# A change to a kernel

A Trainium2 kernel in Tile for eight cores. Each change is traced through the code before it is run; then its result is given, and at the end why.

## The inputs

From the reference program:

~~~python
D_MODEL = 1024
BATCH = 1
SEQ = 256
DEPTH = 1
DEC_BATCH = 1
DEC_SEQ = 1024
PAST_LEN = 128
N_ATT_HEADS = 16
N_KV_GROUPS = 4
ATT_HEAD_DIM = D_MODEL // N_ATT_HEADS
ATT_WIDTH = N_ATT_HEADS * ATT_HEAD_DIM
KV_WIDTH = N_KV_GROUPS * ATT_HEAD_DIM
WINDOW = 128
BLOCK = 128
N_MLSTM_HEADS = 4
MLSTM_WIDTH = D_MODEL
MLSTM_HEAD_DIM = MLSTM_WIDTH // N_MLSTM_HEADS
CHUNK = 128
FORGET_BIAS = 3.0
D_FF = 2816
CONV_WIDTH = 3
EPS = 1e-6
SPLIT_SIZES = (ATT_WIDTH, KV_WIDTH, KV_WIDTH,
               MLSTM_WIDTH, MLSTM_WIDTH, MLSTM_WIDTH, MLSTM_WIDTH,
               2 * N_MLSTM_HEADS, 2 * N_MLSTM_HEADS, 2 * D_MODEL)
IN_WIDTH = int(sum(SPLIT_SIZES))
SPLIT_POINTS = tuple(int(c) for c in np.cumsum(SPLIT_SIZES)[:-1])
kernel_name = "hybrid_bidir_mlstm_swa_encoder"
F32 = jnp.float32
_drawn_inputs = setup_float32
def setup_float32(seed: int = 0) -> dict:
    key = jax.random.key(0)
    ks = jax.random.split(key, 20)
    nrm = lambda k, shape, s: jax.random.normal(k, shape, F32) * s
    gain = lambda k, n: 1.0 + nrm(k, (DEPTH, n), 0.05)
    return {
        "x_prompt": nrm(ks[0], (BATCH, SEQ, D_MODEL), 1.0),
        "x_sample": nrm(ks[1], (DEC_BATCH, DEC_SEQ, D_MODEL), 1.0),
        "pre_mix_norm": gain(ks[2], D_MODEL),
        "w_in": nrm(ks[3], (DEPTH, D_MODEL, IN_WIDTH), D_MODEL ** -0.5),
        "b_in": nrm(ks[4], (DEPTH, IN_WIDTH), 0.02),
        "attn_sink": nrm(ks[5], (DEPTH, N_ATT_HEADS), 0.5),
        "mlstm_norm": gain(ks[6], MLSTM_WIDTH),
        "w_att_branch": nrm(ks[7], (DEPTH, ATT_WIDTH, D_MODEL), ATT_WIDTH ** -0.5),
        "w_mlstm_branch": nrm(ks[8], (DEPTH, MLSTM_WIDTH, D_MODEL), MLSTM_WIDTH ** -0.5),
        "w_out": nrm(ks[9], (DEPTH, D_MODEL, D_MODEL), D_MODEL ** -0.5),
        "post_mix_norm": gain(ks[10], D_MODEL),
        "pre_ffn_norm": gain(ks[11], D_MODEL),
        "w_ffn_up": nrm(ks[12], (DEPTH, D_MODEL, 2 * D_FF), D_MODEL ** -0.5),
        "ffn_conv_w": nrm(ks[13], (DEPTH, CONV_WIDTH, D_FF), CONV_WIDTH ** -0.5),
        "ffn_conv_b": nrm(ks[14], (DEPTH, D_FF), 0.02),
        "w_ffn_down": nrm(ks[15], (DEPTH, D_FF, D_MODEL), D_FF ** -0.5),
        "post_ffn_norm": gain(ks[16], D_MODEL),
    }
def setup_float32(seed=0):
    import zlib
    import numpy as np
    out = dict(_drawn_inputs(seed))
    spreads = {}
    factors = {'attn_sink': 7.523, 'ffn_conv_b': 4.97}
    for name, (base, spread) in spreads.items():
        noise = np.random.default_rng([zlib.crc32(name.encode()), seed]).standard_normal(out[name].shape)
        drawn = base * np.exp(spread * noise) if base else spread * noise
        out[name] = __import__('jax').numpy.asarray(drawn.astype(out[name].dtype))
    for name, factor in factors.items():
        out[name] = (out[name] * factor).astype(out[name].dtype)
    return out
def setup_inputs():
    return {k: jnp.asarray(v).astype(jnp.bfloat16) for k, v in setup_float32(0).items()}
~~~

## The kernel

This version passes the check below. Parts that the changes do not touch are left out, as marked.

~~~python
import numpy as np
import ml_dtypes
import concourse.bass as bass
from concourse import mybir
from concourse.replica_groups import get_cc_xor_peer_info, get_hbm_peer
BF = mybir.dt.bfloat16
F32 = mybir.dt.float32
ACTF = mybir.ActivationFunctionType
ALU = mybir.AluOpType
AX = mybir.AxisListType
EPS = 1e-6
BIG = 1e30
D, FF = 1024, 2816
O_AQ, O_AK, O_AV, O_MQ, O_MK, O_MV, O_MO, O_IF, O_G = 0, 1024, 1280, 1536, 2560, 3584, 4608, 5632, 5648
def input_shard_spec():
    return {}
def _consts():
    p = np.arange(128)
    eye = np.eye(128)
    ij = np.concatenate([eye, eye[:, ::-1]], axis=1).astype(ml_dtypes.bfloat16)
    dist = np.full((128, 4, 128), BIG)
    q, k = p[:, None], p[None, :]
    dist[:, 0] = np.where(k >= q, 128 + q - k, BIG)
    dist[:, 1] = np.abs(q - k)
    dist[:, 2] = np.where(q >= k, 128 + k - q, BIG)
    dist[:, 3] = np.where(q + k >= 127, 255 - q - k, BIG)
    s, t = p[:, None], p[None, :]
    cb = np.zeros((128, 1024))
    cb[:, 0:512] = dist.reshape(128, 512)
    cb[:, 512:640] = s <= t
    cb[:, 640:768] = s >= t
    cb[:, 768:896] = np.where(s > t, BIG, 0)
    cb[:, 896:1024] = np.where(s < t, BIG, 0)
    oh = np.zeros((5, 5, 128))
    for c in range(5):
        oh[c, c] = 1.0
    tab = np.zeros((8, 8))
    slopes = 2.0 ** (-8.0 * np.arange(1, 17) / 16)
    for r in range(8):
        tab[r, 0:4] = slopes[(r // 2) * 4:(r // 2) * 4 + 4]
        tab[r, 4] = r > 0
        tab[r, 5] = r == 7
    bf = ml_dtypes.bfloat16
    return ij, cb.astype(bf), oh.reshape(5, 640).astype(bf), tab.astype(np.float32)
def kernel(tc, ins, outs):
    from contextlib import ExitStack
    nc = tc.nc
    G8 = [list(range(8))]
    pid = nc.partition_id()
    a = pid % 2
    b = pid // 2
    W = {k: ins[k] for k in ins}
    xp, xs = W["x_prompt"][0], W["x_sample"][0]
    w_in, b_in = W["w_in"][0], W["b_in"][0]
    ij_np, cb_np, oh_np, tab_np = _consts()
    ij_d = nc.inline_tensor(ij_np, name="ij_c")
    cb_d = nc.inline_tensor(cb_np, name="cb_c")
    oh_d = nc.inline_tensor(oh_np, name="oh_c")
    tab_d = nc.inline_tensor(tab_np, name="tab_c")
    with ExitStack() as es:
        pool = es.enter_context(tc.sbuf_pool(name="pool", bufs=1))
        wk = es.enter_context(tc.sbuf_pool(name="wk", bufs=2))
        ring1 = es.enter_context(tc.sbuf_pool(name="ring1", bufs=5))
        esP, esA, esM = ExitStack(), ExitStack(), ExitStack()
        ps = esP.enter_context(tc.psum_pool(name="ps", bufs=1))
        pa = esA.enter_context(tc.sbuf_pool(name="pa", bufs=1, reuse_waits="tile"))
        def T(shape, dt=BF, name=None):
            return pool.tile(shape, dt, name=name)
        def TA(shape, dt=BF, name=None):
            return pa.tile(shape, dt, name=name)
        def pmm():
            return ps.tile([128, 512], F32, name="mm", tag="mm", bufs=2)
        def psc():
            return ps.tile([128, 512], F32, name="sc", tag="sc", bufs=2)
        def ptr():
            return ps.tile([128, 1024], BF, name="tr", tag="tr", bufs=2)
        def pacc():
            return ps.tile([128, 512], F32, name="acc", tag="acc", bufs=2)
        def mm(out, pairs):
            n = len(pairs)
            for i, (l, r) in enumerate(pairs):
                nc.tensor.matmul(out, lhsT=l, rhs=r, start=(i == 0), stop=(i == n - 1))
        def wch(ring=None):
            return (ring or ring1).tile([128, 8, 1024], BF, name="wch", tag="wch")
        r_att = TA([128, 384], BF, "r_att")
        r_k = TA([128, 1280], BF, "r_k")
        r_v = TA([128, 5 * 257], BF, "r_v")
        r_g = T([128, 16], F32, "r_g")
        yrA = T([128, 8, 168], BF, "yrA")
        yrM = T([128, 8, 168], BF, "yrM")
        def wslice(off, mul, n):
            return w_in[:, bass.ds(off + b * mul, n)].rearrange("(k p) c -> p k c", p=128)
        def kp(ap):
            return ap.rearrange("(k p) c -> p k c", p=128)
        wX, wA, wB = wch(), wch(), wch()
        xt = [wX[:, i, :] for i in range(5)]
        wbc = TA([128, 1024], BF, "wbc")
        perm = T([128, 128], BF, "perm")
        epsc = T([128, 1], F32, "epsc")
        nc.vector.memset(epsc[:], EPS)
        onesb = T([128, 128], BF, "onesb")
        nc.vector.memset(onesb[:], 1.0)
        warm0 = T([128, 1], F32, "warm0")
        zer = TA([128, 512], BF, "zer")
        nc.gpsimd.memset(zer[:], 0.0)
        nc.sync.dma_start(out=xt[0], in_=xp[bass.ds(a * 128, 128), :])
        nc.scalar.dma_start(out=wbc[:], in_=W["pre_mix_norm"][0:1, :].to_broadcast([128, 1024]))
        nc.scalar.activation(warm0[:], epsc[:], ACTF.Sqrt)
        nc.sync.dma_start(out=perm[:], in_=ij_d[:, bass.ds(a * 128, 128)])
        nc.sync.dma_start(out=xt[1], in_=xs[bass.ds(a * 7 * 128, 128), :])
        nc.sync.dma_start(out=wA[:, :, 0:256], in_=wslice(O_MV, 256, 256))
        bbc = TA([128, 592], BF, "bbc")
        for off, mul, n, c0 in ((O_MV, 256, 256, 0), (O_AV, 64, 64, 256), (O_MO, 256, 256, 336)):
            nc.gpsimd.dma_start(out=bbc[:, c0:c0 + n], in_=b_in[bass.ds(off + b * mul, n)].unsqueeze(0).to_broadcast([128, n]))
        nc.gpsimd.dma_start(out=bbc[:, 320:336], in_=b_in[O_IF:O_IF + 16].unsqueeze(0).to_broadcast([128, 16]))
        for i in range(1, 4):
            nc.sync.dma_start(out=xt[1 + i], in_=xs[bass.ds((a * (7 - 2 * i) + i) * 128, 128), :])
        ij = T([128, 256], BF, "ij")
        nc.sync.dma_start(out=ij[:], in_=ij_d[:])
        nc.sync.dma_start(out=wA[:, :, 256:320], in_=wslice(O_AV, 64, 64))
        nc.sync.dma_start(out=wA[:, :, 320:336], in_=kp(w_in[:, O_IF:O_IF + 16]))
        nc.sync.dma_start(out=wA[:, :, 336:400], in_=wslice(O_AK, 64, 64))
        nc.sync.dma_start(out=wA[:, :, 464:720], in_=wslice(O_AQ, 256, 256))
        prow = T([9, 128], BF, "prow")
        for off, r0 in ((O_AQ, 0), (O_MQ, 2), (O_MK, 4)):
            nc.sync.dma_start(out=prow[r0:r0 + 2, :], in_=b_in[bass.ds(off + b * 256, 256)].rearrange("(j p) -> j p", p=128))
        nc.sync.dma_start(out=prow[6:7, 0:64], in_=b_in[bass.ds(O_AK + b * 64, 64)].unsqueeze(0))
        nc.sync.dma_start(out=prow[6:7, 64:128], in_=b_in[bass.ds(O_AK + b * 64, 64)].unsqueeze(0))
        nc.sync.dma_start(out=prow[7:9, :], in_=W["mlstm_norm"][0, bass.ds(b * 256, 256)].rearrange("(j p) -> j p", p=128))
        nc.sync.dma_start(out=wB[:, :, 0:256], in_=wslice(O_MK, 256, 256))
        cb = TA([128, 1024], BF, "cb")
        nc.sync.dma_start(out=cb[:], in_=cb_d[:])
        tab = T([128, 8], F32, "tab")
        nc.sync.dma_start(out=tab[:], in_=tab_d[bass.ds(pid, 1), :].to_broadcast([128, 8]))
        sink16 = T([128, 4], BF, "sink16")
        nc.sync.dma_start(out=sink16[:], in_=W["attn_sink"][0:1, bass.ds(b * 4, 4)].to_broadcast([128, 4]))
        nc.sync.dma_start(out=wB[:, :, 256:512], in_=wslice(O_MQ, 256, 256))
        nc.sync.dma_start(out=wA[:, :, 720:976], in_=wslice(O_MO, 256, 256))
        ohb = TA([5, 640], BF, "ohb")
        nc.sync.dma_start(out=ohb[:], in_=oh_d[:])
        xo = [wX[:, 5 + h, :] for h in range(2)]
        S = pid
        S7 = 7 - S
        nc.sync.dma_start(out=xo[0][0:1, :], in_=xp[bass.ds((S * 16 + 255) % 256, 1), :])
        nc.sync.dma_start(out=xo[0][1:18, :], in_=xp[bass.ds(S * 16, 17), :])
        nc.sync.dma_start(out=xo[0][18:19, :], in_=xs[bass.ds((S * 64 + 1023) % 1024, 1), :])
        nc.sync.dma_start(out=xo[0][19:84, :], in_=xs[bass.ds(S * 64, 65), :])
        nc.sync.dma_start(out=xo[1][0:65, :], in_=xs[bass.ds(S7 * 64 + 511, 65), :])
        nc.sync.dma_start(out=xo[1][65:66, :], in_=xs[bass.ds((S7 * 64 + 576) % 1024, 1), :])
        nc.sync.dma_start(out=xo[1][66:83, :], in_=xp[bass.ds(S7 * 16 + 127, 17), :])
        nc.sync.dma_start(out=xo[1][83:84, :], in_=xp[bass.ds((S7 * 16 + 144) % 256, 1), :])
        pst = wX[:, 7, 0:128]
        r0 = 0
        for ap, n in ((b_in[O_G:O_G + 2048], 16), (W["post_mix_norm"][0], 8), (W["pre_ffn_norm"][0], 8), (W["post_ffn_norm"][0], 8),
                      (W["ffn_conv_w"][0].rearrange("t c -> (t c)"), 66), (W["ffn_conv_b"][0], 22)):
            nc.sync.dma_start(out=pst[r0:r0 + n, :], in_=ap.rearrange("(j p) -> j p", p=128))
            r0 += n
        oneb8 = T([128, 128], BF, "oneb8")
        nc.gpsimd.memset(oneb8[:], 1.0 / 128)
        I_f32 = T([128, 128], F32, "I_f32")
        half_c = T([128, 1], F32, "half_c")
        nc.vector.memset(half_c[:], -0.5)
        ones_f = TA([128, 128], F32, "ones_f")
        nc.gpsimd.memset(ones_f[:], 1.0)
        ysA = TA([128, 8, 168], BF, "ysA")
        ysM = TA([128, 8, 168], BF, "ysM")
        nc.gpsimd.memset(ysA[:], 0.0)
        nc.gpsimd.memset(ysM[:], 0.0)
        I_b = ij[:, 0:128]
        J_b = ij[:, 128:256]
        dist = cb[:, 0:512]
        mskU, mskD = cb[:, 768:896], cb[:, 896:1024]
        mL, m7 = tab[:, 4:5], tab[:, 5:6]
        hT = TA([128, 8, 640], BF, "hT")
        ss = T([128, 8], F32, "ss")
        v = TA([128, 5, 257], BF, "v")
        av = TA([128, 5, 64], BF, "av")
        gall = T([128, 5, 16], F32, "gall")
        nc.vector.memset(v[:, :, 256:257], 1.0)
        def rms_rows(x, np_, col, out, act_sqrt=True):
            junk = wk.tile([128, 1024], BF, name="junk", tag="junk", bufs=1)
            nc.scalar.activation(junk[0:np_, :], x, ACTF.Square, accum_out=ss[0:np_, col:col + 1])
            st = wk.tile([128, 2], F32, name="st", tag="st")
            if act_sqrt:
                nc.scalar.activation(st[0:np_, 0:1], ss[0:np_, col:col + 1], ACTF.Sqrt, scale=1.0 / D, bias=epsc[0:np_, :])
                nc.vector.reciprocal(st[0:np_, 1:2], st[0:np_, 0:1])
            else:
                nc.gpsimd.tensor_scalar(st[0:np_, 0:1], ss[0:np_, col:col + 1], 1.0 / D, EPS, op0=ALU.mult, op1=ALU.add)
                nc.gpsimd.tensor_tensor(st[0:np_, 1:2], st[0:np_, 0:1], half_c[0:np_, :], op=ALU.pow)
            nc.vector.scalar_tensor_tensor(out, x, st[0:np_, 1:2], wbc[0:np_, :], op0=ALU.mult, op1=ALU.mult)
        def warm_pe(n, c=512):
            pd = pmm()
            for _ in range(n):
                nc.tensor.matmul(pd[:, 0:c], lhsT=zer[:, 0:128], rhs=zer[:, 0:c], start=True, stop=True)
        hs, sts = {}, {}
        def t_sq(i):
            x = xt[i]
            st = sts[i] = wk.tile([128, 4], F32, name="st", tag="st")
            junk = wk.tile([128, 1024], BF, name="junk", tag="junk", bufs=1)
            if i == 0:
                nc.scalar.activation(junk[:, 0:512], x[:, 0:512], ACTF.Square, accum_out=st[:, 2:3])
                nc.vector.tensor_tensor_reduce(out=junk[:, 512:1024], in0=x[:, 512:1024], in1=x[:, 512:1024], scale=1.0, scalar=0.0,
                                               op0=ALU.mult, op1=ALU.add, accum_out=st[:, 3:4])
                nc.vector.tensor_tensor(ss[:, 0:1], st[:, 2:3], st[:, 3:4], op=ALU.add)
            else:
                nc.scalar.activation(junk[:], x, ACTF.Square, accum_out=ss[:, i:i + 1])
            nc.scalar.activation(st[:, 0:1], ss[:, i:i + 1], ACTF.Sqrt, scale=1.0 / D, bias=epsc[:])
        def t_xw(i, eng):
            hs[i] = wk.tile([128, 1024], BF, name="h", tag="h")
            eng.tensor_tensor(hs[i][:], xt[i], wbc[:], op=ALU.mult)
        def t_h(i):
            st, h = sts[i], hs[i]
            nc.vector.reciprocal(st[:, 1:2], st[:, 0:1])
            pts = []
            for z in range(2):
                zs = slice(z * 512, z * 512 + 512)
                nc.vector.tensor_scalar(h[:, zs], h[:, zs], st[:, 1:2], None, op0=ALU.mult)
                pt = ptr()
                for k in range(4 * z, 4 * z + 4):
                    nc.tensor.transpose(pt[:, (k % 4) * 128:(k % 4 + 1) * 128], h[:, k * 128:(k + 1) * 128], perm[:])
                pts.append(pt[:, 0:512].rearrange("p (k t) -> p k t", k=4))
            hs[i] = pts
        def t_ev(i):
            nc.scalar.copy(hT[:, 0:4, i * 128:(i + 1) * 128], hs[i][0])
            nc.vector.tensor_copy(hT[:, 4:8, i * 128:(i + 1) * 128], hs[i][1])
        pgv = {}
        def t_mv(i):
            pg = pgv[i] = pmm()
            mm(pg[:, 0:256], [(hT[:, k, i * 128:(i + 1) * 128], wA[:, k, 0:256]) for k in range(8)])
        def t_mve(i):
            nc.vector.tensor_tensor(v[:, i, 0:256], pgv[i][:, 0:256], bbc[:, 0:256], op=ALU.add)
        def t_ai(i):
            pg = pgv[10 + i] = psc()
            mm(pg[:, 0:80], [(hT[:, k, i * 128:(i + 1) * 128], wA[:, k, 256:336]) for k in range(8)])
        def t_aie(i):
            pg = pgv[10 + i]
            nc.vector.tensor_tensor(av[:, i, :], pg[:, 0:64], bbc[:, 256:320], op=ALU.add)
            nc.vector.tensor_tensor(gall[:, i, :], pg[:, 64:80], bbc[:, 320:336], op=ALU.add)
        def proj1(dst, w, c, scale, bc, c0, dve=False):
            pg = pmm()
            mm(pg[:, 0:320], [(w[:, k, c:c + 128], hT[:, k, c0:c0 + 320]) for k in range(8)])
            if dve:
                nc.vector.tensor_scalar(dst[:, c0:c0 + 320], pg[:, 0:320], scale, bcol[:, bc:bc + 1], op0=ALU.mult, op1=ALU.add)
            else:
                nc.scalar.activation(dst[:, c0:c0 + 320], pg[:, 0:320], ACTF.Identity, bias=bcol[:, bc:bc + 1], scale=scale)
        kT = TA([128, 2, 640], BF, "kT")
        akT = TA([128, 640], BF, "akT")
        aqT = TA([128, 2, 640], BF, "aqT")
        mqT = TA([128, 2, 640], BF, "mqT")
        og = TA([128, 5, 256], BF, "og")
        bcol = T([128, 9], F32, "bcol")
        mnorm = bcol[:, 7:9]
        def per_core_cols():
            pt = ptr()
            nc.tensor.transpose(pt[:, 0:9], prow[0:9, :], I_b[0:9, 0:9])
            nc.vector.tensor_scalar(bcol[:, 0:2], pt[:, 0:2], -0.125, None, op0=ALU.mult)
            nc.vector.tensor_copy(bcol[:, 2:4], pt[:, 2:4])
            nc.vector.tensor_scalar(bcol[:, 4:6], pt[:, 4:6], 0.0625, None, op0=ALU.mult)
            nc.vector.tensor_copy(bcol[:, 6:7], pt[:, 6:7])
            nc.vector.tensor_scalar(bcol[:, 7:9], pt[:, 7:9], 16.0, None, op0=ALU.mult)
            nc.gpsimd.tensor_copy(wA[:, :, 400:464], wA[:, :, 336:400])
        def p_ak(c0):
            proj1(akT[:], wA, 336, 1.0, 6, c0, c0 > 0)
        def p_aq(j, c0):
            proj1(aqT[:, j, :], wA, 464 + 128 * j, -0.125, j, c0, c0 > 0)
        gsel = T([128, 4, 5], F32, "gsel")
        fx = T([128, 4, 10], F32, "fx")
        lf = T([128, 10], F32, "lf")
        Bc = T([128, 10], F32, "Bc")
        tot = T([128, 10], F32, "tot")
        pre = T([128, 10], F32, "pre")
        u = T([128, 10], F32, "u")
        ur = T([128, 256], F32, "ur")
        scn = T([128, 256], BF, "scn")
        scd = T([128, 128], BF, "scd")
        dg = T([128, 10], F32, "dg")
        bm = T([128, 20], F32, "bm")
        cu = T([128, 10], F32, "cu")
        sg = T([128, 16], F32, "sg")
        def g0():
            for c, e in enumerate((a * 4 + b, (1 - a) * 4 + b, a * 4 + b + 8, (1 - a) * 4 + b + 8)):
                nc.vector.tensor_copy(gsel[:, c, :].unsqueeze(2), gall[:, :, bass.ds(e, 1)])
            nc.vector.tensor_scalar(fx[:, 0, :], gsel[:, 2:4, :].rearrange("p c i -> p (c i)"), 3.0, None, op0=ALU.add)
            nc.scalar.activation(fx[:, 1, :], fx[:, 0, :], ACTF.Abs)
            nc.scalar.activation(fx[:, 2, :], fx[:, 1, :], ACTF.Exp, scale=-1.0)
            nc.scalar.activation(fx[:, 3, :], fx[:, 2, :], ACTF.Ln, bias=1.0)
            nc.vector.scalar_tensor_tensor(lf[:], fx[:, 0, :], 0.0, fx[:, 3, :], op0=ALU.min, op1=ALU.subtract)
            nc.scalar.activation(fx[:, 2, 0:1], fx[:, 3, 0:1], ACTF.Exp)
        E_ = mybir.EngineType
        with tc.manual_schedule(engines={E_.PE, E_.DVE, E_.Activation}):
            warm_pe(8)
            t_sq(0)
            t_xw(0, nc.vector)
            t_sq(1)
            t_h(0)
            t_xw(1, nc.vector)
            t_ev(0)
            t_sq(2)
            t_mv(0)
            t_h(1)
            t_xw(2, nc.vector)
            t_ev(1)
            t_mve(0)
            t_sq(3)
            t_mv(1)
            t_xw(3, nc.gpsimd)
            t_h(2)
            t_ev(2)
            t_mve(1)
            t_sq(4)
            t_mv(2)
            t_ai(0)
            t_ai(1)
            t_xw(4, nc.gpsimd)
            t_h(3)
            t_aie(0)
            t_aie(1)
            t_ev(3)
            t_mve(2)
            per_core_cols()
            p_ak(0)
            t_mv(3)
            t_ai(2)
            t_h(4)
            t_ev(4)
            t_mve(3)
            t_aie(2)
        p_aq(0, 0)
        t_mv(4)
        t_mve(4)
        p_aq(1, 0)
        for i in (3, 4):
            t_ai(i)
            t_aie(i)
        g0()
        p_ak(320)
        nsink = T([128, 4], F32, "nsink")
        nc.gpsimd.tensor_scalar(nsink[:], sink16[:], -1.0, None, op0=ALU.mult)
        Dh = TA([128, 4, 512], F32, "Dh")
        for r in range(4):
            nc.gpsimd.tensor_scalar(Dh[:, r, :], dist, tab[:, r:r + 1], None, op0=ALU.mult)
        cf = TA([128, 384], F32, "cf")
        nc.gpsimd.tensor_copy(cf[:, 0:256], cb[:, 512:768])
        nc.gpsimd.tensor_copy(cf[:, 256:384], ij[:, 128:256])
        nc.gpsimd.tensor_copy(I_f32[:], ij[:, 0:128])
        triU, triD, J_f = cf[:, 0:128], cf[:, 128:256], cf[:, 256:384]
        I_f = I_f32[:]
        s_att = TA([128, 384], BF, "s_att")
        nc.gpsimd.tensor_copy(s_att[:, 0:128], akT[:, 0:128])
        nc.gpsimd.tensor_copy(s_att[:, 128:256], akT[:, 512:640])
        nc.gpsimd.tensor_copy(s_att[:, 256:320], av[:, 0, :])
        nc.gpsimd.tensor_copy(s_att[:, 320:384], av[:, 4, :])
        oR = [None, None]
        esC = ExitStack()
        cc = esC.enter_context(tc.collective(
            replica_groups=G8,
            shared_outs=[r_att[:], r_k[:], r_v[:], r_g[:], yrA[:], yrM[:]],
            sems=6))
        def pair_send(sem, sends):
            for arm in tc.SwitchCoreId([mybir.EngineType.Pool], n=128):
                pr = get_hbm_peer(arm.pa)
                to = dict(pid=pr.peer_pid, routing_id=pr.peer_routing_id, dma_engine_mask=pr.peer_dma_mask)
                for dst, src in sends:
                    cc.remote_dma(dst, src, remote_sem=cc.sems[sem], **to)
            cc.wait_inc(cc.sems[sem], 16 * len(sends), acquire=[d for d, _ in sends])
        p_aq(0, 320)
        p_aq(1, 320)
        def chunk(src3, ring=None):
            t = wch(ring)
            nc.sync.dma_start(out=t[:], in_=src3)
            return t
        wg = [chunk(kp(w_in[:, O_G + 1024 * j:O_G + 1024 * (j + 1)])) for j in range(2)]
        gt = T([128, 16, 168], BF, "gt")
        xTo = T([128, 8, 168], BF, "xTo")
        hTo = T([128, 8, 168], BF, "hTo")
        pcol = T([128, 128], F32, "pcol")
        bgh = T([128, 16], F32, "bgh")
        mA = T([128, 8, 168], BF, "mA")
        def f_mo(i):
            pg = pmm()
            mm(pg[:, 0:256], [(hT[:, k, i * 128:(i + 1) * 128], wA[:, k, 720:976]) for k in range(8)] + [(oneb8[:], bbc[:, 336:592])])
            th = wk.tile([128, 256], F32, name="oth", tag="oth")
            nc.scalar.activation(th[:], pg[:, 0:256], ACTF.Tanh, scale=0.5)
            nc.gpsimd.tensor_scalar(og[:, i, :], th[:], 0.5, 0.5, op0=ALU.mult, op1=ALU.add)
        def f_own(h):
            idm = I_b[0:84, 0:84] if h == 0 else J_b[0:84, 44:128]
            hh = wk.tile([128, 1024], BF, name="hh", tag="h")
            rms_rows(xo[h][0:84, :], 84, 5 + h, hh[0:84, :], act_sqrt=False)
            for src, dst in ((xo[h], xTo), (hh, hTo)):
                pt = ptr()
                for k in range(8):
                    nc.tensor.transpose(pt[:, k * 84:(k + 1) * 84], src[0:84, k * 128:(k + 1) * 128], idm)
                nc.vector.tensor_copy(dst[:, :, h * 84:(h + 1) * 84], pt[:, 0:672].rearrange("p (k t) -> p k t", k=8))
            for c in (h * 84, h * 84 + 18):
                nc.gpsimd.tensor_scalar(xTo[:, :, c:c + 1], xTo[:, :, c:c + 1], mL, None, op0=ALU.mult)
        def f_pst():
            pt = ptr()
            nc.tensor.transpose(pt[:, 0:128], pst, I_b)
            nc.vector.tensor_copy(pcol[:], pt[:, 0:128])
            nc.gpsimd.tensor_scalar(bgh[:], pcol[:, 0:16], 0.5, None, op0=ALU.mult)
        def f_gate(m):
            pg = pmm()
            w = wg[m // 8]
            mm(pg[:, 0:168], [(w[:, k, (m % 8) * 128:(m % 8 + 1) * 128], hTo[:, k, :]) for k in range(8)])
            th = wk.tile([128, 168], BF, name="gth", tag="gth")
            nc.scalar.activation(th[:], pg[:, 0:168], ACTF.Tanh, scale=0.5, bias=bgh[:, m:m + 1])
            nc.gpsimd.tensor_scalar(gt[:, m, :], th[:], 0.5, 0.5, op0=ALU.mult, op1=ALU.add)
        def ymov(yr, kt, h0, h1):
            bb, j = kt // 2, kt % 2
            return yr[:, 2 * bb + h0:2 * bb + h1, j * 84:(j + 1) * 84]
        def f_wa(m):
            pg = pmm()
            mm(pg[:, 0:168].rearrange("p (a c) -> p a c", a=2), [(wts['wa'][:, k, m * 128:(m + 1) * 128], ymov(yrA, k, 0, 2)) for k in range(8)])
            nc.vector.tensor_tensor(mA[:, m, :], pg[:, 0:168], gt[:, m, :], op=ALU.mult)
        def g1():
            pg = pacc()
            nc.tensor.matmul(pg[:, 0:5], lhsT=triU, rhs=lf[:, 0:5], start=True, stop=True)
            nc.tensor.matmul(pg[:, 5:10], lhsT=triD, rhs=lf[:, 5:10], start=True, stop=True)
            nc.tensor.matmul(pg[:, 16:26], lhsT=ones_f[:], rhs=lf[:], start=True, stop=True)
            nc.vector.tensor_copy(tot[:], pg[:, 16:26])
            nc.vector.memset(pre[:], 0.0)
            for i in (2, 3, 4):
                nc.gpsimd.tensor_tensor(pre[:, i:i + 1], pre[:, i - 1:i], tot[:, i - 1:i], op=ALU.add)
            for i in (3, 2, 1):
                nc.vector.tensor_tensor(pre[:, 5 + i:6 + i], pre[:, 6 + i:7 + i], tot[:, 6 + i:7 + i], op=ALU.add)
            nc.vector.tensor_tensor(Bc[:], pg[:, 0:10], pre[:], op=ALU.add)
            nc.vector.tensor_tensor(u[:], gsel[:, 0:2, :].rearrange("p c i -> p (c i)"), Bc[:], op=ALU.subtract)
        def g2():
            pu = pacc()
            nc.tensor.transpose(pu[0:5, 0:128], u[:, 0:5], I_f)
            nc.tensor.transpose(pu[0:5, 128:256], u[:, 5:10], J_f)
            nc.vector.tensor_copy(ur[0:5, :], pu[0:5, 0:256])
            for d in range(2):
                nc.vector.tensor_tensor_scan(scn[0:5, d * 128:(d + 1) * 128], ur[0:5, d * 128:(d + 1) * 128], ur[0:5, d * 128:(d + 1) * 128],
                                             -BIG, op0=ALU.max, op1=ALU.max)
                nc.vector.tensor_scalar(dg[0:5, d * 5:d * 5 + 5], I_f[0:5, 0:5], scn[0:5, d * 128 + 127:d * 128 + 128], None, op0=ALU.mult)
            nc.vector.tensor_copy(scd[0:5, ::-1], scn[0:5, 128:256])
        def g3():
            pb = pacc()
            nc.tensor.matmul(pb[:, 0:10], lhsT=ones_f[0:5, :], rhs=dg[0:5, :], start=True, stop=True)
            nc.tensor.matmul(pb[:, 10:15], lhsT=scn[0:5, 0:128], rhs=I_b[0:5, 0:5], start=True, stop=True)
            nc.tensor.matmul(pb[:, 15:20], lhsT=scd[0:5, :], rhs=I_b[0:5, 0:5], start=True, stop=True)
            nc.vector.tensor_copy(bm[:], pb[:, 0:20])
            nc.vector.memset(cu[:], 0.0)
            nc.vector.memset(sg[:], 0.0)
            for i in (2, 3, 4):
                nc.vector.tensor_tensor(cu[:, i:i + 1], cu[:, i - 1:i], bm[:, i - 1:i], op=ALU.max)
            nc.gpsimd.tensor_copy(sg[:, 0:5], u[:, 0:5])
            nc.gpsimd.tensor_copy(sg[:, 5:6], tot[:, 0:1])
            nc.gpsimd.tensor_tensor(sg[:, 6:7], pre[:, 4:5], tot[:, 4:5], op=ALU.add)
            nc.vector.tensor_tensor(sg[:, 7:8], cu[:, 0:1], bm[:, 0:1], op=ALU.max)
            nc.vector.tensor_tensor(sg[:, 8:9], cu[:, 4:5], bm[:, 4:5], op=ALU.max)
        def f_kx():
            pair_send(1, [(r_k[:], kT[:].rearrange("p j t -> p (j t)")), (r_v[:], v[:].rearrange("p i e -> p (i e)"))])
        def f_gx():
            pair_send(2, [(r_g[:], sg[:])])
        pair_send(0, [(r_att[:], s_att[:])])
        fillers = []
        F = fillers.append
        def fk(j, c0):
            return lambda: proj1(kT[:, j, :], wB, 128 * j, 0.0625, 4 + j, c0, j == 0)
        def fq(j, c0):
            return lambda: proj1(mqT[:, j, :], wB, 256 + 128 * j, 1.0, 2 + j, c0)
        F(fk(0, 0)); F(g1); F(fk(0, 320)); F(fk(1, 0)); F(g2); F(fk(1, 320)); F(f_kx)
        F(fq(0, 0)); F(g3); F(f_gx); F(fq(0, 320)); F(fq(1, 0)); F(fq(1, 320))
        F(f_pst)
        F(lambda: f_own(0))
        F(lambda: f_own(1))
        wts = {}
        F(lambda: wts.update(wa=chunk(kp(W["w_att_branch"][0]))))
        for i in range(5):
            F(lambda i=i: f_mo(i))
        F(lambda: wts.update(wm=chunk(kp(W["w_mlstm_branch"][0])), wo=chunk(kp(W["w_out"][0]))))
        for m in range(16):
            F(lambda m=m: f_gate(m))
        def fill(n):
            for _ in range(n):
                if fillers:
                    fillers.pop(0)()
        pm = esM.enter_context(tc.sbuf_pool(name="pm", bufs=2, reuse_waits="tile"))
        def pm1(shape, dt=BF, name=None):
            return pm.tile(shape, dt, name=name, bufs=1)
        def kb(i0, i1):
            return akT[:, i0 * 128:i1 * 128]
        def avs(i0, i1):
            return [av[:, i, :] for i in range(i0, i1)]
        def segs_of(i):
            if i == 0:
                return [(kb(0, 1), avs(0, 1), 1, 2), (r_att[:, 0:128], [r_att[:, 256:320]], 3, 4)]
            if i == 1:
                return [(kb(1, 3), avs(1, 3), 1, 3)]
            if i < 4:
                return [(kb(i - 1, i + 2), avs(i - 1, i + 2), 0, 3)]
            return [(kb(3, 5), avs(3, 5), 0, 2), (r_att[:, 128:256], [r_att[:, 320:384]], 3, 4)]
        def to_send(ys, yo, i, scale):
            pt = ptr()
            for j in range(2):
                nc.tensor.transpose(pt[:, j * 128:(j + 1) * 128], yo[:, j * 128:(j + 1) * 128], I_b)
            to_send_evac(ys, pt, i, scale)
        def to_send_evac(ys, pt, i, scale, split=False):
            if split:
                s0 = 2 * (i - 1)
                dst = ys[:, s0:s0 + 2, :].rearrange("p s (j c) -> p j s c", j=2)[:, :, :, 19:83]
                src = pt[:, 0:256].rearrange("p (j s t) -> p j s t", j=2, s=2)
                nc.vector.tensor_tensor(dst, src, scale.unsqueeze(2).unsqueeze(3).to_broadcast([128, 2, 2, 64]), op=ALU.mult)
            for j in range(0 if split else 2):
                if i == 0:
                    dst = ys[:, :, j * 84 + 1:j * 84 + 17]
                    src = pt[:, j * 128:(j + 1) * 128].rearrange("p (s t) -> p s t", s=8)
                else:
                    s0 = 2 * (i - 1)
                    dst = ys[:, s0:s0 + 2, j * 84 + 19:j * 84 + 83]
                    src = pt[:, j * 128:(j + 1) * 128].rearrange("p (s t) -> p s t", s=2)
                if scale is None:
                    nc.vector.tensor_copy(dst, src)
                else:
                    nc.scalar.activation(dst, src, ACTF.Copy, scale=scale[:, j:j + 1])
            y4 = ys[:].rearrange("p s (j c) -> p s j c", j=2)
            if i == 0:
                nc.gpsimd.tensor_copy(y4[:, 1:8, :, 0:1], y4[:, 0:7, :, 16:17])
                nc.gpsimd.tensor_copy(y4[:, 0:7, :, 17:18], y4[:, 1:8, :, 1:2])
            else:
                s0 = 2 * (i - 1)
                e = min(s0 + 2, 7)
                eng = nc.vector if split else nc.gpsimd
                eng.tensor_copy(y4[:, s0 + 1:e + 1, :, 18:19], y4[:, s0:e, :, 82:83])
                f0 = max(s0 - 1, 0)
                eng.tensor_copy(y4[:, f0:s0 + 1, :, 83:84], y4[:, f0 + 1:s0 + 2, :, 19:20])
        blk = {}
        def at_s(p):
            i, rp = order[p // 2], p % 2
            if rp == 0:
                blk[i] = dict(nm=pm.tile([128, 4], F32, name="anm", tag="anm", bufs=3), sm=pm.tile([128, 16], F32, name="asm", tag="asm", bufs=3))
            B = blk[i]
            B[rp] = pm.tile([128, 2, 384], BF, name="P", tag="P", bufs=3)
            for rr in range(2):
                r = 2 * rp + rr
                p0 = 64 * rr
                pS = psc()
                sS = pm.tile([128, 384], F32, name="sS", tag="sS", bufs=3)
# ... lines 541 to 558 left out
        def at_t(p):
            i, rp = order[p // 2], p % 2
            B = blk[i]
            nb = sum(len(x[1]) for x in segs_of(i))
            pT = ptr()
            for rr in range(2):
                for j in range(nb):
                    nc.tensor.transpose(pT[:, (rr * nb + j) * 128:(rr * nb + j + 1) * 128], B[rp][:, rr, j * 128:(j + 1) * 128], I_b)
            PT = pm.tile([128, 768], BF, name="PT", tag="PT", bufs=3)
            nc.vector.tensor_copy(PT[:, 0:2 * nb * 128], pT[:, 0:2 * nb * 128])
            B[rp] = PT
        def at_v(p):
            i, rp = order[p // 2], p % 2
            B = blk[i]
# ... lines 573 to 579 left out
            if rp == 1:
# ... lines 581 to 583 left out
                yo = pm.tile([128, 256], BF, name="yo", tag="yo")
# ... lines 585 to 588 left out
        def at_step(p):
            if p < 10:
                at_s(p)
            yield
            if 0 <= p - 1 < 10:
                at_t(p - 1)
            yield
            if 0 <= p - 2 < 10:
                at_v(p - 2)
            if p >= 4 and p % 2 == 0:
                i = order[(p - 4) // 2]
                to_send(ysA, blk[i]["yo"], i, None)
        for p in range(6):
            for _ in at_step(p):
# ... lines 603 to 641 left out
        def scores(ksrc, n0, n1):
            pS = psc()
            mm(pS[:, 0:n1 - n0], [(ksrc(j), mqT[:, j, n0:n1]) for j in range(2)])
            return pS
# ... lines 646 to 650 left out
        def expw():
            return pm.tile([128, 512], BF, name="ew", tag="ew", bufs=3)
# ... lines 653 to 667 left out
        def peer_tile(jb):
            n0, n1 = (0, 128) if jb == 0 else (128, 640)
            pS = scores(lambda j: rk[:, j, jb * 128:(jb + 1) * 128], n0, n1)
            e = expw()
            nc.scalar.activation(e[:, 0:n1 - n0], Gb[:, 1, n0:n1], ACTF.Exp, scale=-1.0, bias=r_g[:, jb:jb + 1])
            nc.vector.tensor_tensor(Apt[:, jb, 0:n1 - n0], pS[:, 0:n1 - n0], e[:, 0:n1 - n0], op=ALU.mult)
# ... lines 674 to 690 left out
        def fin_d(i, mid=None):
            B = fs[i]
            st = B["st"] = pm.tile([128, 8], F32, name="mst", tag="mst", bufs=5)
            dp = ((0, B["pU"]), (1, B["pD"]))
            for d, p_ in dp:
                nc.vector.scalar_tensor_tensor(st[:, 6 + d:7 + d], p_[:, 256:257], -1.0, flo[:, d * 5 + i:d * 5 + i + 1], op0=ALU.mult, op1=ALU.max)
            if mid:
                mid()
            for d, p_ in dp:
                nc.vector.tensor_tensor(st[:, d:d + 1], p_[:, 256:257], st[:, 6 + d:7 + d], op=ALU.max)
        def fin_r(i):
            B = fs[i]
            st = B["st"]
            nc.vector.reciprocal(st[:, 2:4], st[:, 0:2])
            t1 = B["t1"] = pm.tile([128, 256], F32, name="mt1", tag="mt1", bufs=3)
            nc.scalar.activation(t1[:], B["pU"][:, 0:256], ACTF.Copy, scale=st[:, 2:3])
        def fin_s(i):
            B = fs[i]
            st, t1 = B["st"], B["t1"]
            hb = B["hb"] = pm.tile([128, 256], BF, name="mhb", tag="mhb", bufs=4)
# ... lines 711 to 719 left out
        def fin_y(i):
            B = fs[i]
            yo = B["yo"] = pm.tile([128, 256], BF, name="yom", tag="yom", bufs=2)
            nc.vector.tensor_scalar(yo[:], B["hb"][:], B["st"][:, 6:7], None, op0=ALU.mult)
        def fin_c(i, split=False):
            pt = ptr()
            for j in range(2):
                nc.tensor.transpose(pt[:, j * 128:(j + 1) * 128], fs[i]["yo"][:, j * 128:(j + 1) * 128], I_b)
            to_send_evac(ysM, pt, i, mnorm, split)
        def wa_mm(m, pg):
            o = pg[:, (m % 3) * 168:(m % 3 + 1) * 168].rearrange("p (a c) -> p a c", a=2)
            mm(o, [(wts['wa'][:, k, m * 128:(m + 1) * 128], ymov(yrA, k, 0, 2)) for k in range(8)])
        def wa_ev(m0, pg, n):
            nc.vector.tensor_tensor(mA[:, m0:m0 + n, :], pg[:, 0:n * 168].rearrange("p (m c) -> p m c", m=n), gt[:, m0:m0 + n, :], op=ALU.mult)
        def fix(yr, halves=(0, 1)):
            y5 = yr[:].rearrange("p (b a) (j c) -> p b a j c", a=2, j=2)
            for a0 in halves:
                for d, s in ((17, 16), (83, 82)):
                    dst = y5[:, :, a0, :, d:d + 1].squeeze(3)
                    src = y5[:, :, 1 - a0, :, s:s + 1].squeeze(3)
                    nc.vector.scalar_tensor_tensor(dst, src, m7, dst, op0=ALU.mult, op1=ALU.add)
# ... lines 741 to 748 left out
        for p in range(6, 14):
            for z, _ in enumerate(at_step(p)):
                if z < 2:
                    fill(1)
                if mt:
                    mt.pop(0)()
        incA = cc.remote_dma_broadcast_einops(yrA[:], ysA[:], remote_sem=cc.sems[3], rearrange="R p S f -> S p R f")
        cc.wait_inc(cc.sems[3], incA, acquire=[yrA[:]])
        while mt:
# ... lines 758 to 764 left out
        def up_chunk(c, ring):
            n = 512 if c < 5 else 256
            t = wch(ring)
            if c:
                gate_src = yrA if c == 1 else yrM
                nc.gpsimd.tensor_copy(t[0:1, 0, 0:1], gate_src[0:1, 0, 0:1])
                nc.gpsimd.tensor_copy(t[0:1, 0, 512:513], gate_src[0:1, 0, 0:1])
            nc.sync.dma_start(out=t[:, :, 0:n], in_=kp(up_w[:, c * 512:c * 512 + n]))
            nc.sync.dma_start(out=t[:, :, 512:512 + n], in_=kp(up_w[:, FF + c * 512:FF + c * 512 + n]))
            wu[c] = t
        up_chunk(0, ring1)
        with tc.manual_schedule(engines={E_.PE, E_.DVE, E_.Activation, E_.Pool, E_.SP}):
# ... lines 777 to 813 left out
            wa_mm(7, wa2)
            incM = cc.remote_dma_broadcast_einops(yrM[:], ysM[:], remote_sem=cc.sems[4], rearrange="R p S f -> S p R f")
            cc.wait_inc(cc.sems[4], incM, acquire=[yrM[:]])
            wa_ev(0, wa0, 3)
# ... lines 818 to 823 left out
        ps = es.enter_context(tc.psum_pool(name="psb", bufs=1))
# ... lines 825 to 827 left out
        def TB(shape, dt=BF, name=None):
            return pbp.tile(shape, dt, name=name)
        def pb_():
            return ps.tile([128, 512], F32, name="b", tag="b", bufs=6)
        def pacc2():
            return ps.tile([128, 512], F32, name="ac2", tag="ac2", bufs=2)
# ... lines 834 to 837 left out
        def dn_chunk(c, ring):
            n = 8 if c < 2 else 6
            t = wch(ring)
            nc.sync.dma_start(out=t[:, 0:n, :], in_=kp(W["w_ffn_down"][0, c * 1024:c * 1024 + n * 128, :]))
            wd[c] = t
# ... lines 843 to 852 left out
        def bc(col, n, w):
            return col.unsqueeze(2).to_broadcast([128, n, w])
        def merge(h, q):
            c0 = h * 84
            pg = pb_()
            p3 = pg[:, 0:336].rearrange("p (m t) -> p m t", m=4)
            for m4 in range(4):
                m = q * 4 + m4
                mm(p3[:, m4, :], [(wts['wm'][:, k, m * 128:(m + 1) * 128], ymov(yrM, k, h, h + 1).squeeze(1)) for k in range(8)])
            t = wkb.tile([128, 4, 84], F32, name="mgt", tag="mgt")
            nc.vector.tensor_tensor(t[:], p3, gt[:, 8 + q * 4:12 + q * 4, c0:c0 + 84], op=ALU.mult)
            nc.vector.tensor_tensor(mg[:, q * 4:q * 4 + 4, c0:c0 + 84], t[:], mA[:, q * 4:q * 4 + 4, c0:c0 + 84], op=ALU.add)
        def warm(func):
            d = wkb.tile([1, 1], F32, name="warm", tag="warm")
            nc.scalar.activation(d[:], epsc[0:1, :], func)
        def rstd_bc(sq, n, out=None):
            pn = pacc2()
            mm(pn[:, 0:n], [(onesb[:], sq[:, m, 0:n]) for m in range(8)])
            s_ = wkb.tile([128, 84], F32, name="rs", tag="rs")
            nc.scalar.activation(s_[:, 0:n], pn[:, 0:n], ACTF.Sqrt, scale=1.0 / D, bias=epsc[:])
            r_ = out if out is not None else wkb.tile([128, 84], F32, name="rr", tag="rr")[:, 0:n]
            nc.vector.reciprocal(r_, s_[:, 0:n])
            return r_
        def wo_mm(h, q):
            pg = pb_()
            for m4 in range(4):
                m = q * 4 + m4
                mm(pg[:, m4 * 84:(m4 + 1) * 84], [(wts['wo'][:, k, m * 128:(m + 1) * 128], mg[:, k, h * 84:h * 84 + 84]) for k in range(8)])
            return pg
        class MixNorm:
            def __init__(self, h):
                self.h = h
                self.sq = wkb.tile([128, 8, 84], BF, name="sqa", tag="sq")
                self.ow = wkb.tile([128, 8, 84], F32, name="ow", tag="ow")
            def evac(self, q, pg):
                sl = slice(q * 4, q * 4 + 4)
                p3 = pg[:, 0:336].rearrange("p (m t) -> p m t", m=4)
                nc.scalar.activation(self.sq[:, sl, :], p3, ACTF.Square)
                nc.vector.tensor_tensor(self.ow[:, sl, :], p3, bc(wpm[:, sl], 4, 84), op=ALU.mult)
            def first(self):
                h, ow = self.h, self.ow
                c0 = h * 84
                rs = rstd_bc(self.sq, 84)
                self.sq2 = wkb.tile([128, 8, 84], BF, name="sqb", tag="sq")
                for q in range(2):
                    sl = slice(q * 4, q * 4 + 4)
                    nc.vector.tensor_tensor(ow[:, sl, :], ow[:, sl, :], rs[:, 0:84].unsqueeze(1).to_broadcast([128, 4, 84]), op=ALU.mult)
                    nc.vector.tensor_tensor(x1[:, sl, c0:c0 + 84], ow[:, sl, :], xTo[:, sl, c0:c0 + 84], op=ALU.add)
                    nc.vector.tensor_tensor(xw[:, sl, c0:c0 + 84], x1[:, sl, c0:c0 + 84], bc(wpf[:, sl], 4, 84), op=ALU.mult)
                    nc.scalar.activation(self.sq2[:, sl, :], x1[:, sl, c0:c0 + 84], ACTF.Square)
            def second(self):
                c0 = self.h * 84
                rstd_bc(self.sq2, 84, rs2[:, c0:c0 + 84])
                nc.gpsimd.tensor_tensor(h2[:, :, c0:c0 + 84], xw[:, :, c0:c0 + 84], rs2[:, c0:c0 + 84].unsqueeze(1).to_broadcast([128, 8, 84]), op=ALU.mult)
# ... lines 907 to 921 left out
        NU = 6
        def up_mm(i, pg, h0, h1):
            src = xw if i < NU else h2
            w = wu[i // 4]
            ca = (i % 4) * 128
            for z in range(2):
                mm(pg[:, z * 168 + h0 * 84:z * 168 + h1 * 84], [(w[:, k, z * 512 + ca:z * 512 + ca + 128], src[:, k, h0 * 84:h1 * 84]) for k in range(8)])
        def up_act(i, pg):
            asb = wkb.tile([128, 168], F32, name="asb", tag="asb")
# ... lines 931 to 934 left out
            def shifted(off0, off1):
                base = asb[:]
                return bass.AP(tensor=base.tensor, offset=base.offset + off0, ap=[base.ap[0], [84 + off1 - off0, 2], [1, 82]])
            cv = wkb.tile([128, 2, 82], F32, name="cv", tag="cv")
# ... lines 939 to 941 left out
            ge = wkb.tile([128, 2, 82], F32, name="ge", tag="ge")
# ... lines 943 to 948 left out
        def res_rows(h):
            if h == 0:
                src = x1[:, :, 1:83]
            else:
                xr = wkb.tile([128, 8, 84], F32, name="xr", tag="ow")
                nc.gpsimd.tensor_copy(xr[:, :, 81::-1], x1[:, :, 85:167])
                src = xr[:, :, 0:82]
            for q in range(2):
                pt = pb_()
                for m4 in range(4):
                    nc.tensor.transpose(pt[0:82, m4 * 128:(m4 + 1) * 128], src[:, q * 4 + m4, :], I_f32[:])
                nc.scalar.copy(x1T[h][:, q * 512:(q + 1) * 512], pt[0:82, :])
# ... lines 961 to 985 left out
        def down_alloc(nb):
            return [pb_() for _ in range(nb)]
        def dmm(po, h, m, k0, k1):
            per = 8 // len(po)
            for k in range(k0, k1):
                nc.tensor.matmul(po[m // per][:, (m % per) * 82:(m % per + 1) * 82], lhsT=wd[k // 8][:, k % 8, m * 128:(m + 1) * 128],
                                 rhs=f[:, k, h, :], start=(k == 0), stop=(k == 21))
        def fin_evac(h, po, q, sq, ow):
            per = 8 // len(po)
            sl = slice(q * per, q * per + per)
            p3 = po[q][:, 0:per * 82].rearrange("p (m t) -> p m t", m=per)
            dst = (lambda t_: t_[:, sl, 0:82]) if h == 0 else (lambda t_: t_[:, sl, 81::-1])
            nc.scalar.activation(dst(sq), p3, ACTF.Square)
            nc.vector.tensor_tensor(dst(ow), p3, bc(wpo[:, sl], per, 82), op=ALU.mult)
        def fin_tail(h, sq, ow):
# ... lines 1001 to 1007 left out
            st = wkb.tile([128, 2], F32, name="fst", tag="fst")
            nc.scalar.activation(st[0:82, 0:1], pn[0:82, 0:1], ACTF.Sqrt, scale=1.0 / D, bias=epsc[0:82, :])
            nc.vector.reciprocal(st[0:82, 1:2], st[0:82, 0:1])
            oA = wk.tile([128, 1024], BF, name="oA", tag="h")
# ... lines 1012 to 1026 left out
            def ov(ap, p):
                v_ = ap.rearrange("(s p) d -> p s d", p=p)
                return v_ if h == 0 else v_[:, ::-1, :]
# ... lines 1030 to 1035 left out
        sqf = [wkb.tile([128, 8, 84], BF, name="sqf", tag="sq") for _ in range(2)]
        owf = [wkb.tile([128, 8, 84], F32, name="owf", tag="ow") for _ in range(2)]
# ... lines 1038 to 1056 left out
~~~

## The check

Each version is built for the chip and then run in the instruction-level simulator with its race detector on. The run must end, and the outputs must be finite and agree with the reference within bounds. A version can fail by a data race, a semaphore race, a deadlock, NaN or inf, wrong values, a read of memory that it has not written, or a refusal by the build. The simulator fills memory that was never written with NaN and refuses most reads of bytes that still belong to an earlier tile. Tile gives a tile its slot at its first write; tiles of one tag take their slots in the order in which the code first writes them, while other ready work may be reordered; a deadlock over slots is found when the kernel is built.

## Change 1, to the kernel above

~~~diff
--- before.py
+++ after.py
@@ -164,8 +164,6 @@
         nc.gpsimd.memset(ones_f[:], 1.0)
         ysA = TA([128, 8, 168], BF, "ysA")
         ysM = TA([128, 8, 168], BF, "ysM")
-        nc.gpsimd.memset(ysA[:], 0.0)
-        nc.gpsimd.memset(ysM[:], 0.0)
         I_b = ij[:, 0:128]
         J_b = ij[:, 128:256]
         dist = cb[:, 0:512]
@@ -206,8 +204,11 @@
                 nc.scalar.activation(junk[:], x, ACTF.Square, accum_out=ss[:, i:i + 1])
             nc.scalar.activation(st[:, 0:1], ss[:, i:i + 1], ACTF.Sqrt, scale=1.0 / D, bias=epsc[:])
         def t_xw(i, eng):
-            hs[i] = wk.tile([128, 1024], BF, name="h", tag="h")
-            eng.tensor_tensor(hs[i][:], xt[i], wbc[:], op=ALU.mult)
+            if i in (2, 3):
+                hs[i] = (ysM, ysA)[i - 2][:].rearrange("p s c -> p (s c)")[:, 0:1024]
+            else:
+                hs[i] = wk.tile([128, 1024], BF, name="h", tag="h")[:]
+            eng.tensor_tensor(hs[i], xt[i], wbc[:], op=ALU.mult)
         def t_h(i):
             st, h = sts[i], hs[i]
             nc.vector.reciprocal(st[:, 1:2], st[:, 0:1])
@@ -292,37 +293,37 @@
             t_sq(0)
             t_xw(0, nc.vector)
             t_sq(1)
+            t_xw(2, nc.gpsimd)
             t_h(0)
             t_xw(1, nc.vector)
+            t_h(1)
             t_ev(0)
             t_sq(2)
             t_mv(0)
-            t_h(1)
-            t_xw(2, nc.vector)
             t_ev(1)
+            t_xw(3, nc.gpsimd)
+            t_h(2)
             t_mve(0)
             t_sq(3)
             t_mv(1)
-            t_xw(3, nc.gpsimd)
-            t_h(2)
             t_ev(2)
+            t_xw(4, nc.gpsimd)
+            t_h(3)
             t_mve(1)
             t_sq(4)
             t_mv(2)
             t_ai(0)
+            t_ev(3)
             t_ai(1)
-            t_xw(4, nc.gpsimd)
-            t_h(3)
+            per_core_cols()
+            t_h(4)
             t_aie(0)
+            t_mve(2)
             t_aie(1)
-            t_ev(3)
-            t_mve(2)
-            per_core_cols()
             p_ak(0)
+            t_ev(4)
             t_mv(3)
             t_ai(2)
-            t_h(4)
-            t_ev(4)
             t_mve(3)
             t_aie(2)
         p_aq(0, 0)
@@ -334,6 +335,8 @@
             t_aie(i)
         g0()
         p_ak(320)
+        nc.gpsimd.memset(ysA[:], 0.0)
+        nc.gpsimd.memset(ysM[:], 0.0)
         nsink = T([128, 4], F32, "nsink")
         nc.gpsimd.tensor_scalar(nsink[:], sink16[:], -1.0, None, op0=ALU.mult)
         Dh = TA([128, 4, 512], F32, "Dh")
~~~

### Trace

1. Hunks in order.
 - Hunk 1 removes the two early Pool memsets of `ysA` and `ysM` (pool `pa`, [128, 8, 168] bf16).
 - Hunk 2 makes `t_xw` write i=2 into `ysM` and i=3 into `ysA`, 1024 columns each. Rows 0, 1 and 4 keep wk tag "h" (2 slots), now held as an AP.
 - Hunk 3 reorders the manual block over PE, DVE and Activation, and moves `t_xw(2)` from DVE to Pool. Tags touched: "tr", "mm", "sc", "st", "junk", "h".
 - Hunk 4 puts the memsets back after `p_ak(320)`.

2. Are the new views legal? `rearrange("p s c -> p (s c)")[:, 0:1024]` spans 8*168 = 1344 contiguous elements, so 1024 fits. `t_h` slices it as `h[:, zs]` and `h[:, k * 128:(k + 1) * 128]`, at most column 1024. The partition dimension is untouched. `eng.tensor_tensor(hs[i], ...)` receives an AP in every branch, since the "h" branch ends in `[:]`. The Pool multiply reads `xt[2]` and `wbc`, both SBUF, both filled by printed DMAs; the Trainium skill (GPSIMD page) bars only PSUM. Legal.

3. Is anything in `ysA`/`ysM` read before it is written? `t_xw` writes columns 0:1024, `t_h` scales and transposes just those. Columns 1024:1344 are untouched until the new memsets, which cover `[:]`. The next printed users are `to_send(ysA, ...)`, `to_send_evac(ysM, ...)` and the broadcasts, all later in the code. The halo slots that rely on zero are therefore zeroed after the scratch use. The memsets need to wait for the transposes of t_h(2) and t_h(3): a write after a read on the same tile, which Tile orders by semaphore. Closed.

4. Tag "tr" has 2 slots and each `t_h` takes two tiles. Now `t_h(1)` stands before `t_ev(0)`: does that lock?
 PE order: 8 transposes of row 0, 8 of row 1, then t_mv(0). Row 1's first tile needs tile 0 freed by `nc.scalar.copy(hT[:, 0:4...` of t_ev(0); its second needs tile 1 freed by the DVE copy.
 ACT order: sq(0), sq(1), ev(0); none needs row 1's transposes.
 DVE order: h(0) scales, xw(1), h(1) reciprocal and scales, ev(0) copy. The h(1) scales write SBUF `h` and need only st(1) and xw(1). So ev(0) runs while PE waits, and PE resumes. No cycle between engine queues.

5. Remaining "tr" trips. ev(1) precedes h(2), ev(2) precedes h(3), ev(3) precedes `per_core_cols()`. That takes one tile; h(4) takes the other slot, then the one freed by the six DVE reads of `pt`, which precede h(4)'s DVE work. The last, ev(4), follows p_ak(0) on ACT; p_ak's matmuls follow h(4)'s transposes on PE and need nothing from ev(4). Free of a cycle.

6. Tag "st", 2 slots: st(2) in sq(2) needs h(0)'s reads, already issued on DVE; st(3) needs h(1); st(4) needs h(2). Each `t_h(i)` follows `t_sq(i)` in the code: 2 after sq(2), 3 after sq(3), 4 after sq(4). Tag "h": row 4 takes row 0's slot, freed by h(0)'s transposes long before.

7. Tag "mm", 2 slots: warm, mv0, mv1, mv2, p_ak(0), mv3. mv2 needs mve(0); p_ak(0) needs mve(1); mv3 needs mve(2).
 On DVE, mve(2) follows aie(0), which needs only t_ai(0), and t_ai(0) precedes p_ak(0) on PE. Tag "sc": ai(2) needs aie(0), also earlier. Both hold.

8. Data order for the moved readers. p_ak(0) reads hT columns 0:320, blocks 0 to 2, written by ev(0..2). It reads `bcol` and wA 336:464, set in `per_core_cols`, which still precedes it. mv(3) follows ev(3); ai(2) follows ev(2); t_mv(4) outside follows ev(4). `gall` is complete before `g0()`. No reader overtakes its writer.

9. Pool is not in the first manual set, so its ready work may be reordered, and tile dependencies order xw(2) before h(2), xw(3) before h(3), and the memsets last. Late memsets gate `ysA` sends only. The maths is unchanged: the same product and bf16 rounding on another engine. Omitted parts such as `at_s` do not touch these views as far as the printed lines show.

10. Weighing: no certain fault emerged. The riskiest access is row 1's transposes into "tr" slots still held for ev(0); it closes because `nc.scalar.copy(hT[:, 0:4, ...` and its DVE twin depend on nothing behind PE's wait. A slot deadlock at build is the residual risk. The forecast is a pass.

Verdict before the run: it passes the check (chance of passing: 84 in 100).

### Result

The version passed the check.

## Why change 1 passed

A near version deadlocked:

~~~text
concourse.bass_interp.DeadlockException: Deadlock detected!
Tile tr_387 (needed by I-388, InstMatmult from kernel.py::256) is waiting for a slot of tag 'tr' (without tag= or offset=, a tile's tag is its name) of pool 'ps' (bufs=2); all of that tag's slots are held by tr_371, tr_377.
Tile wch_1512 (needed by I-1513, InstDMACopy from kernel.py::373) is waiting for a slot of tag 'wch' (without tag= or offset=, a tile's tag is its name) of pool 'ring1' (bufs=5); all of that tag's slots are held by wch_122, wch_123, wch_124, wch_542, wch_544.
If the tiles on a line above must be live at the same time, raise bufs= for their tag or give some of them another tag.
[cut]
~~~

From that version to this one:

~~~diff
--- before.py
+++ after.py
@@ -316,9 +316,9 @@
             t_ev(3)
             t_ai(1)
+            per_core_cols()
             t_h(4)
             t_aie(0)
             t_mve(2)
             t_aie(1)
-            per_core_cols()
             p_ak(0)
             t_ev(4)
~~~

The tightest place is PSUM tag `tr`: `ptr()` has `bufs=2`, and each `t_h` takes both slots, freed only by its `t_ev`. `tc.manual_schedule` covers PE, DVE and Activation, so their work there follows the written order.

In this version `per_core_cols()` stands after `t_ev(3)` and before `t_h(4)`. Its tile takes a slot freed by `t_ev(3)`. `t_h(4)` takes the other slot, then the one freed by the reads into `bcol`, which precede `t_h(4)` on DVE.

The near version put `per_core_cols()` after `t_h(4)` but before `t_ev(4)`. Then `t_h(4)` held both slots, the message's `tr_371` and `tr_377`, and the `prow` transpose, I-388 (the message's line 256, counted from the diff's line numbers), needed a third tile, `tr_387`. The DVE half of `t_ev(4)` stood behind the `bcol` reads of that very transpose. Its ACT half stood behind the `p_ak(0)` evacuation, whose matmuls queued on PE behind the same transpose. Neither slot could be freed. The waiting `wch_1512` is likely a consequence.

The rule, a tile waits until its tag has a free slot, comes from the message; the order comes from the code. Tile found this while building, so nothing reached a chip.

The trace in hindsight. Step 5 decided it: it placed `per_core_cols()` between `t_ev(3)` and `t_h(4)` and followed the slot hand-over. Step 10 named a different place as the riskiest, row 1's transposes, which closes as step 4 says.

False details: step 5, "six DVE reads of `pt`": there are five, columns 0:2, 2:4, 4:6, 6:7 and 7:9. Step 8, "wA 336:464, set in `per_core_cols`": that function writes 400:464; the `O_AK` DMA fills 336:400. Step 9, "gate `ysA` sends only": the second memset gates the `ysM` sends too.

Step 9 rested in part on left-out lines such as those of `at_s`. The pass settles the slot-deadlock doubt of step 10 at build.

To carry over. When reordering inside a manual schedule, count the live tiles of each small PSUM tag at every new allocation, and check that the reads freeing a slot do not stand, on their own engine's order, behind work that waits for that allocation.
